# A change to a kernel

A Trainium2 kernel in raw Bass. Each change is traced through the code before it is run; then its result is given, and at the end why.

## The inputs

From the reference program:

~~~python
D_MODEL = 1024
BATCH = 1
SEQ = 1024
DEPTH = 2
POOL_WINDOWS = (2, 4, 8, 16)
N_POOL_GROUPS = 4
POOL_GROUP = D_MODEL // N_POOL_GROUPS
HEAD_DIM = 64
N_HEADS = D_MODEL // HEAD_DIM
N_KV_HEADS = 4
GROUP_SIZE = N_HEADS // N_KV_HEADS
N_BRANCH = 3
CMP_LEN = 32
CMP_STRIDE = 16
CMP_HIDDEN = 4 * HEAD_DIM
SLC_LEN = 64
N_SEL = 4
WINDOW = 256
Q_BLOCK = 128
FORCED_SCORE = 1.0e4
N_BUCKETS = 32
MAX_DISTANCE = 128
D_FF = (7 * D_MODEL) // 2
N_EXPERTS = 8
TOP_K = 2
EPS = 1e-6
NEG = -1e30
TINY = 1e-30
kernel_name = "yoco_pool_nsa_moe_hybrid"
_drawn_inputs = setup_inputs
def setup_inputs(seed: int = 0) -> dict:
    key = jax.random.key(seed)
    ks = iter(jax.random.split(key, 32))
    f32 = jnp.float32
    def nrm(shape, fan_in):
        return jax.random.normal(next(ks), shape, f32) * (fan_in ** -0.5)
    def gain(shape):
        return 1.0 + 0.05 * jax.random.normal(next(ks), shape, f32)
    n_a = DEPTH // 2
    n_b = DEPTH - n_a
    n_dense = (DEPTH + 1) // 2
    n_moe = DEPTH // 2
    HD = N_HEADS * HEAD_DIM
    return {
        "x": jax.random.normal(next(ks), (BATCH, SEQ, D_MODEL), f32),
        "rel_bias": 0.5 * jax.random.normal(next(ks), (N_BUCKETS, N_HEADS), f32),
        "norm_mix": gain((DEPTH, D_MODEL)),
        "norm_ffn": gain((DEPTH, D_MODEL)),
        "pool_w": nrm((n_a, N_POOL_GROUPS, POOL_GROUP, POOL_GROUP), POOL_GROUP),
        "pool_scale": gain((n_a, D_MODEL)),
        "norm_kv": gain((D_MODEL,)),
        "w_kv": nrm((D_MODEL, 2 * N_BRANCH * N_KV_HEADS * HEAD_DIM), D_MODEL),
        "g_k": gain((N_BRANCH, HEAD_DIM)),
        "cmp_pos": 0.1 * jax.random.normal(next(ks), (2, CMP_LEN, HEAD_DIM), f32),
        "cmp_w1": nrm((2, CMP_LEN * HEAD_DIM, CMP_HIDDEN), CMP_LEN * HEAD_DIM),
        "cmp_w2": nrm((2, CMP_HIDDEN, HEAD_DIM), CMP_HIDDEN),
        "w_qg": nrm((n_b, D_MODEL, HD + N_BRANCH * N_HEADS), D_MODEL),
        "g_q": gain((n_b, HEAD_DIM)),
        "w_o": nrm((n_b, HD, D_MODEL), HD),
        "ffn_wg": nrm((n_dense, D_MODEL, D_FF), D_MODEL),
        "ffn_wu": nrm((n_dense, D_MODEL, D_FF), D_MODEL),
        "ffn_wd": nrm((n_dense, D_FF, D_MODEL), D_FF),
        "router": nrm((n_moe, D_MODEL, N_EXPERTS), D_MODEL),
        "moe_wg": nrm((n_moe, N_EXPERTS, D_MODEL, D_FF), D_MODEL),
        "moe_wu": nrm((n_moe, N_EXPERTS, D_MODEL, D_FF), D_MODEL),
        "moe_wd": nrm((n_moe, N_EXPERTS, D_FF, D_MODEL), D_FF),
    }
def setup_inputs(seed=0):
    import zlib
    import numpy as np
    out = dict(_drawn_inputs(seed))
    spreads = {}
    factors = {'norm_kv': 2.702, 'g_k': 4.384, 'g_q': 4.023}
    for name, (base, spread) in spreads.items():
        noise = np.random.default_rng([zlib.crc32(name.encode()), seed]).standard_normal(out[name].shape)
        drawn = base * np.exp(spread * noise) if base else spread * noise
        out[name] = __import__('jax').numpy.asarray(drawn.astype(out[name].dtype))
    for name, factor in factors.items():
        out[name] = (out[name] * factor).astype(out[name].dtype)
    return out
~~~

## The kernel

This version passes the check below. Parts that the changes do not touch are left out, as marked.

~~~python
import concourse.bass as bass
from concourse import mybir
from contextlib import ExitStack, contextmanager
F32, F32R, I32, U32 = mybir.dt.float32, mybir.dt.float32r, mybir.dt.int32, mybir.dt.uint32
ALU, ACT, AX = mybir.AluOpType, mybir.ActivationFunctionType, mybir.AxisListType
SEQ, TILES, EPS = 1024, 8, 1e-6
N_GRP, GRP = 4, 256
N_EXP = 8
N_HEADS, N_KV, DH = 16, 4, 64
N_BUCKETS = 32
NEG, LOWEST = -1e30, -3.0e38
NEAR, CB = 384, 120
# ... lines 13 to 20 left out
def phase_semaphores(nc):
    taken = []
    def new(name):
        taken.append(nc.alloc_semaphore(name))
# ... lines 25 to 28 left out
P = 128
# ... lines 30 to 38 left out
def swiglu_jobs(nc, name, wgu, wd, jobs, n_jobs, gather, y_rows, ident, widths):
    with ExitStack() as ctx:
        new_semaphore = ctx.enter_context(phase_semaphores(nc))
        def sb(n, shape, dt=F32):
            return ctx.enter_context(nc.sbuf_tensor(f"{name}_{n}", shape, dt))
# ... lines 44 to 71 left out
        s_tr, s_tr_hi, s_tr_lo = sem("tr_done"), sem("tr_hi_done"), sem("tr_lo_done")
# ... lines 73 to 108 left out
        def _(pool):
# ... lines 110 to 114 left out
            with pool.Fori(0, job_count(pool)) as j:
                pool.wait_ge(s_tr, j * KT + KT)
# ... lines 117 to 126 left out
        def _(act):
            def tr_hi(j1):
                for k in range(KT):
                    act.wait_ge(s_tr, j1 * KT + (k + 1))
# ... lines 131 to 177 left out
        def _(dve):
# ... lines 179 to 187 left out
            with dve.Fori(0, job_count(dve)) as j:
                def job(tiles):
                    W = tiles * P
                    unit = 12 // tiles
# ... lines 192 to 206 left out
                    def add_y(q):
                        for u in range(2 * tiles):
                            t, h = u // 2, u % 2
                            dve.wait_ge(s_yready, (j * NG + q) * 24 + (48 + unit * (u + 1)))
                            dve.wait_ge(s_yadded, (j * NG + q) * 24 + unit * (u + 1))
                            dve.tensor_tensor(yacc[:, t, h * 512:(h + 1) * 512], yacc[:, t, h * 512:(h + 1) * 512],
                                              y_ps[u % 4][:, :], ALU.add).then_inc(s_yadded, unit)
# ... lines 214 to 242 left out
        def _(pe):
            pe.sem_inc(s_gu, 2)
            pe.sem_inc(s_yready, 48)
            def transpose_rows(j1):
                pe.wait_ge(s_rows, j1 * 16 * CAP + 16 * CAP)
                for k in range(KT):
# ... lines 249 to 252 left out
                    last.then_inc(s_tr, 1)
            transpose_rows(0)
            with pe.Fori(0, job_count(pe)) as j:
                def job(tiles):
                    W = tiles * P
                    unit = 12 // tiles
                    def gate_up(n, s):
# ... lines 260 to 262 left out
                        for half, (out, done) in enumerate(((gate_ps[s], s_gate), (up_ps[s], s_gu))):
# ... lines 264 to 269 left out
                    def down(q, b):
# ... lines 271 to 273 left out
                        for u in range(2 * tiles):
                            t, h = u // 2, u % 2
                            out = y_ps[u % 4][:, :]
                            pe.wait_ge(s_yadded, Q * 24 + (24 + unit * max(u - 3, 0)))
                            for a in range(GROUP):
                                rows = slice(t * P, (t + 1) * P)
                                cols = slice(h * 512, (h + 1) * 512)
# ... lines 281 to 284 left out
                            last.then_inc(s_yready, unit)
# ... lines 286 to 308 left out
def row_rstd(pool, chain, rstd, sums, width, minus_half):
    chain.step(pool.tensor_scalar(rstd, sums, 1.0 / width, EPS, ALU.mult, ALU.add))
# ... lines 311 to 323 left out
def pool_mixer(nc, x, gain_mix, gain_ffn, pool_scale, pool_w, bands, x_mid, h_ffn):
    with ExitStack() as ctx:
        new_semaphore = ctx.enter_context(phase_semaphores(nc))
        def sb(n, shape, dt=F32):
            return ctx.enter_context(nc.sbuf_tensor(f"pool_{n}", shape, dt))
# ... lines 329 to 370 left out
        def _(pool):
            pool.memset(minus_half[:, :], -0.5).then_inc(s_half, 1)
            pool.wait_ge(s_half, 1)
            def tile(i, s):
                chain = Chain(pool, s_pool, i * 2)
                for half in range(2):
                    col = slice(2 * half + s, 2 * half + s + 1)
# ... lines 378 to 404 left out
        def _(dve):
            dve.wait_ge(s_const, 80)
            def tile(i, s):
# ... lines 408 to 418 left out
                dve.tensor_tensor(mid[s][:, :], mid[s][:, :], xt[s][:, :], ALU.add).then_inc(s_mid, 1)
# ... lines 420 to 448 left out
def add_norm(nc, name, a, b, gain, x_out, h_out, ident, xt_hi=None, xt_lo=None, router=None, logits=None):
    with ExitStack() as ctx:
        new_semaphore = ctx.enter_context(phase_semaphores(nc))
        def sb(n, shape, dt=F32):
            return ctx.enter_context(nc.sbuf_tensor(f"{name}_{n}", shape, dt))
# ... lines 454 to 527 left out
        def _(dve):
            if n_const:
                dve.wait_ge(s_const, 16 * n_const)
            def tile(i, s):
# ... lines 532 to 534 left out
                dve.tensor_tensor(xt[s][:, :], at[s][:, :], bt[s][:, :], ALU.add).then_inc(s_x, 1)
# ... lines 536 to 569 left out
def project(nc, name, xt_hi, xt_lo, w, w_gain, n_chunks, out):
    C = 512
    with ExitStack() as ctx:
        new_semaphore = ctx.enter_context(phase_semaphores(nc))
        def sb(n, shape, dt=F32):
            return ctx.enter_context(nc.sbuf_tensor(f"{name}_{n}", shape, dt))
# ... lines 576 to 652 left out
        def _(pe):
            pe.sem_inc(s_first_half, 1)
            pe.sem_inc(s_ready, 1)
            with pe.Fori(0, n_chunks) as c:
                for half in range(2):
                    pe.wait_ge(s_lo, c * 2 + half + 3)
                    for i in range(TILES):
                        if half == 0:
                            pe.wait_ge(s_copied, c * TILES + (i + 1))
                        for k in range(HK):
                            kk = half * HK + k
                            rows = slice(i * P, (i + 1) * P)
# ... lines 665 to 672 left out
def split_heads(nc, qkv, k_gain, ident, kt, qt_dram, gates):
    NH = N_HEADS + 2 * N_KV
    with ExitStack() as ctx:
        new_semaphore = ctx.enter_context(phase_semaphores(nc))
        def sb(n, shape, dt=F32):
            return ctx.enter_context(nc.sbuf_tensor(f"heads_{n}", shape, dt))
# ... lines 679 to 695 left out
        s_sq, s_ss, s_rs, s_norm, s_hi, s_lo, s_tr, s_out = (
# ... lines 697 to 726 left out
        def _(act):
            act.wait_ge(s_gate, 16)
            act.activation(gate_raw[:, :, :], gate_raw[:, :, :], ACT.Exp, scale=-1.0).then_inc(s_gate_exp, 1)
            def tile(i, s):
# ... lines 731 to 735 left out
                if begun(i, 1):
                    act.wait_ge(s_tr, i * 3)
# ... lines 738 to 740 left out
                for half in range(2):
                    act.wait_ge(s_tr, i * 3 + half + 1)
# ... lines 743 to 745 left out
                act.wait_ge(s_tr, i * 3 + 3)
# ... lines 747 to 752 left out
        def _(dve):
            dve.wait_ge(s_gate_exp, 1)
            chain = Chain(dve, s_chain, 0)
            chain.step(dve.tensor_scalar(gate_raw[:, :, :], gate_raw[:, :, :], 1.0, None, ALU.add))
            chain.step(dve.reciprocal(gates[:, :, :], gate_raw[:, :, :]))
            dve.wait_ge(s_const, 16)
            def tile(i, s):
                dve.wait_ge(s_sq, i + 1)
                dve.tensor_reduce(ss[s][:, :], squares[:, :, :], AX.X, ALU.add).then_inc(s_ss, 1)
# ... lines 762 to 773 left out
        def _(pe):
            def tile(i, s):
# ... lines 776 to 778 left out
                for half in range(2):
                    for h in range(8):
                        last = pe.transpose(q_ps[half][:, h, :], qst[:, half * 8 + h, :, :].rearrange("p a d -> p (a d)").bitcast(F32), ident)
                    last.then_inc(s_tr, 1)
# ... lines 783 to 787 left out
                last.then_inc(s_tr, 1)
            pairs(pe, tile)
def compress_keys(nc, qkv, pos, w1, w2, kc_gain, ident, kct, vc):
    NBL = 64
    with ExitStack() as ctx:
        new_semaphore = ctx.enter_context(phase_semaphores(nc))
        def sb(n, shape, dt=F32):
            return ctx.enter_context(nc.sbuf_tensor(f"cmp_{n}", shape, dt))
# ... lines 796 to 803 left out
        blk = [sb(f"blk{s}", [P, N_KV, NBL]) for s in range(2)]
        hidT = [sb(f"hidT{s}", [P, 2, N_KV, NBL]) for s in range(2)]
        kc = sb("kc", [NBL, N_KV, DH])
        sq = sb("sq", [NBL, N_KV, DH])
        ss = sb("ss", [NBL, N_KV])
        minus_half = sb("minus_half", [NBL, N_KV])
        kg = sb("kg", [NBL, DH])
        kst = sb("kst", [NBL, N_KV, 2, DH])
        t_ps = [ctx.enter_context(nc.psum_tensor(f"cmp_t{s}", [P, MP], F32)) for s in range(4)]
        h_ps = [ctx.enter_context(nc.psum_tensor(f"cmp_h{s}", [P, N_KV, NBL], F32)) for s in range(2)]
        o_ps = [ctx.enter_context(nc.psum_tensor(f"cmp_o{s}", [NBL, N_KV, DH], F32)) for s in range(2)]
        s_const, s_z, s_half, s_zero = sem("const"), sem("z"), sem("half"), sem("zero")
        s_tr, s_zt, s_blk, s_h, s_hid, s_o, s_fin = (sem(n) for n in ("tr", "zt", "blk", "h", "hid", "o", "fin"))
# ... lines 817 to 821 left out
        def _(sp):
# ... lines 823 to 831 left out
            sp.dma_start(kg[:, :], kc_gain.to_broadcast([NBL, DH])).then_inc(s_const, 16)
# ... lines 833 to 841 left out
        def _(act):
            for z in range(2):
                for g in range(N_KV):
                    act.wait_ge(s_tr, z * N_KV + g + 1)
# ... lines 846 to 854 left out
            for g in range(N_KV):
                for copy in range(2):
                    act.copy(kct[:, g, copy * NBL:(copy + 1) * NBL], t_ps[g][:, 0:NBL]).then_inc(s_fin, 1)
            act.wait_ge(s_fin, 2 * N_KV)
        @block.vector
        def _(dve):
# ... lines 861 to 863 left out
            for z in range(2):
                for l in range(16):
# ... lines 866 to 868 left out
                    dve.tensor_scalar(blk[l % 2][:, :, :], zt[z][:, :, l:l + 8 * (NBL - 1) + 1:8], posT[:, z, l:l + 1], None,
                                      ALU.add).then_inc(s_blk, 1)
# ... lines 871 to 876 left out
            dve.tensor_reduce(ss[:, :], sq[:, :, :], AX.X, ALU.add).then_inc(s_ss, 1)
            dve.wait_ge(s_rs, 1)
            chain.step(dve.tensor_tensor(kc[:, :, :], kc[:, :, :],
                                         ss[:, :].rearrange("p (h a) -> p h a", a=1).to_broadcast([NBL, N_KV, DH]), ALU.mult))
            dve.tensor_tensor(kc[:, :, :], kc[:, :, :],
                              kg[:, :].rearrange("p (a d) -> p a d", a=1).to_broadcast([NBL, N_KV, DH]), ALU.mult).then_inc(s_norm, 1)
        @block.tensor
        def _(pe):
            pe.wait_ge(s_z, 16 * 2 * (MP // P) * N_KV)
            for z in range(2):
                for g in range(N_KV):
# ... lines 888 to 891 left out
                    last.then_inc(s_tr, 1)
# ... lines 893 to 914 left out
            for g in range(N_KV):
                last = pe.transpose(t_ps[g][:, 0:NBL], kst[:, g, :, :].rearrange("p a d -> p (a d)"), ident[0:NBL, 0:NBL])
            last.then_inc(s_ktr, 1)
def bias_tables(nc, rel_bias, onehot, win_mask, vec_dram, win, cmpb):
    NB1 = N_BUCKETS + 1
    with ExitStack() as ctx:
# ... lines 921 to 930 left out
        def _(sp):
# ... lines 932 to 941 left out
            for a in range(8):
                sp.dma_start(cmpb[16 * a:16 * a + 16, :, :], phases[:, :, 7 - a:7 - a + CB]).then_inc(s_out, 16)
            sp.wait_ge(s_out, 16 * (P + 9))
        @block.vector
        def _(dve):
            dve.memset(tab[N_BUCKETS:NB1, :], NEG).then_inc(s_neg, 1)
            for n, (a, b) in enumerate(spans):
# ... lines 949 to 951 left out
        def _(pe):
            pe.wait_ge(s_in, 32)
            pe.wait_ge(s_neg, 1)
            for n, (a, b) in enumerate(spans):
                pe.matmul(ps[n][:, 0:b - a], tab[:, :], hot[:, a:b], start=True, stop=True).then_inc(s_mm, 1)
def attend(nc, qkv, qt_dram, kt, kct, vc, gates, win, cmpb, sel_const, row_valid, ident, ot_dram):
    with ExitStack() as ctx:
        new_semaphore = ctx.enter_context(phase_semaphores(nc))
        def sb(n, shape, dt=F32):
            return ctx.enter_context(nc.sbuf_tensor(f"att_{n}", shape, dt))
        def sem(n):
            return new_semaphore(f"att_{n}")
        R = N_HEADS // N_KV
        NBL, NSB = 64, 16
        vs, vw = sb("vs", [P, TILES, N_KV * DH]), sb("vw", [P, TILES, N_KV * DH])
        qt = [sb(f"qt{s}", [P, N_HEADS, P], F32R) for s in range(2)]
        p_slc = [sb(f"p_slc{s}", [P, R, SEQ]) for s in range(2)]
        p_win = [sb(f"p_win{s}", [P, R, 3 * P]) for s in range(2)]
        p_cmp = [sb(f"p_cmp{s}", [P, N_HEADS, NBL]) for s in range(2)]
        shares = sb("shares", [P, N_HEADS, NBL])
        near = [sb(f"near{s}", [P, 2 * P]) for s in range(2)]
        pt = [sb(f"pt{s}", [P, R, P]) for s in range(4)]
        ot = [sb(f"ot{s}", [P, 2, P]) for s in range(2)]
        mx, neg_max, sums, scale = sb("mx", [P, 8, 2]), sb("neg_max", [P, 8]), sb("sums", [P, 8]), sb("scale", [P, 8])
        c_mx, c_rs = sb("c_mx", [P, N_HEADS]), sb("c_rs", [P, N_HEADS])
        c_scale = [sb(f"c_scale{s}", [P, N_HEADS]) for s in range(2)]
        group_p = sb("group_p", [P, N_KV, NBL])
        imp, pick, top = sb("imp", [P, N_KV, NSB]), sb("pick", [P, N_KV, NSB]), sb("top", [P, N_KV])
        sel = [sb(f"sel{s}", [P, N_KV, NSB]) for s in range(2)]
        consts = sb("consts", [P, 2 * TILES + 1, NSB])
        valid = sb("valid", [P, 1])
        s_ps = [ctx.enter_context(nc.psum_tensor(f"att_s{s}", [P, SEQ], F32)) for s in range(2)]
        t_ps = [ctx.enter_context(nc.psum_tensor(f"att_t{s}", [P, R, P], F32)) for s in range(2)]
        o_ps = [ctx.enter_context(nc.psum_tensor(f"att_o{s}", [P, 512], F32)) for s in range(2)]
        s_const, s_qt = sem("const"), [sem(f"qt{s}") for s in range(2)]
        s_scores, s_sread, s_negmax, s_exp, s_scale, s_slc_scaled, s_win_scaled = (
            sem(n) for n in ("scores", "sread", "negmax", "exp", "scale", "slc_scaled", "win_scaled"))
        s_cready, s_cexp, s_cscale, s_cscaled, s_sel, s_near = (
            sem(n) for n in ("cready", "cexp", "cscale", "cscaled", "sel", "near"))
# ... lines 991 to 1000 stand in the diff
            return ([("cmp", 0, 0)] + [("win", (t - i + 2) * P, t) for t in range(w0, i + 1)]
                    + [("slc", t * P, t) for t in range(i + 1)])
        first_pt = [0]
        for u in range(4 * TILES):
            first_pt.append(first_pt[-1] + len(key_tiles(u)))
        def part(u, b0):
            n, b = len(key_tiles(u)), max(b0, 2)
            return range(first_pt[u] + n * (b - 2) // 6, first_pt[u] + n * (b - 1) // 6) if b0 >= 2 else range(0)
        @block.sync
        def _(sp):
            sp.dma_start(vs[:, :, :], qkv[:, 768:1024].rearrange("(i p) n -> p i n", p=P)).then_inc(s_const, 16)
            sp.dma_start(vw[:, :, :], qkv[:, 1280:1536].rearrange("(i p) n -> p i n", p=P)).then_inc(s_const, 16)
            sp.dma_start(consts[:, :, :], sel_const).then_inc(s_const, 16)
            sp.dma_start(valid[:, :], row_valid).then_inc(s_const, 16)
            def load_q(i):
                sp.dma_start(qt[i % 2][:, :, :].bitcast(F32), qt_dram[i * P:(i + 1) * P, :].rearrange("p (h t) -> p h t", t=P)
                             ).then_inc(s_qt[i % 2], 16)
            load_q(0)
# ... lines 1019 to 1027 stand in the diff
                sp.wait_ge(s_ot_out[s], 16 * 2 * TILES)
        @block.gpsimd
        def _(pool):
            def scale_cmp(i):
                pool.wait_ge(s_cscale, i + 1)
                pool.tensor_tensor(p_cmp[i % 2][:, :, :], p_cmp[i % 2][:, :, :],
                                   c_scale[i % 2][:, :].rearrange("p (h a) -> p h a", a=1).to_broadcast([P, N_HEADS, NBL]),
                                   ALU.mult).then_inc(s_cscaled, 1)
            def near_bias(u, r):
                i, g = divmod(u, 4)
                n = (u - 8) * R + r
                pool.wait_ge(s_sel, i - 1)
                if n >= 2:
                    v, q = divmod(n - 2, R)
                    pool.wait_ge(s_sread, unit_step(v + 8, 2 * q) + 1)
                pool.tensor_tensor(near[n % 2][:, :].rearrange("p (b c) -> p b c", c=DH),
                                   win[:, 4 * g + r, P:3 * P].rearrange("p (b c) -> p b c", c=DH),
                                   sel[i % 2][:, g, 2 * i - 2:2 * i + 2].rearrange("p (b a) -> p b a", a=1).to_broadcast([P, 4, DH]),
                                   ALU.add).then_inc(s_near, 1)
            def scale_win(k):
                u, b = divmod(k, 8)
# ... lines 1049 to 1054 stand in the diff
                    for b in range(8):
                        if i >= 2 and b % 2 == 0:
# ... lines 1057 to 1064 stand in the diff
            def copy_pt(m):
                act.wait_ge(s_tr, m + 1)
                if m >= 4:
                    act.wait_ge(s_pv, m - 3)
                rows = NBL if m in first_pt else P
                act.copy(pt[m % 4][0:rows, :, :], t_ps[m % 2][0:rows, :, :]).then_inc(s_pt_act, 1)
            def scale_slc(k):
                u, b = divmod(k, 8)
                p = p_slc[u % 2][:, b // 2, 0:(u // 4 + 1) * P]
                act.wait_ge(s_scale, k + 1)
                act.mul(p, p, scale[:, k % 8:k % 8 + 1]).then_inc(s_slc_scaled, 1)
            def copy_out(u):
                act.wait_ge(s_pv, first_pt[u + 1])
                if u >= 2:
                    act.wait_ge(s_ot_out[u % 2], 16 * (u // 2))
                act.copy(ot[u % 2][:, :, :], o_ps[u % 2][:, 0:2 * P].rearrange("p (a q) -> p a q", a=2)).then_inc(s_oevac, 1)
            def values_part(u, b):
                for m in part(u, b):
                    if m == first_pt[u] + 1 and u >= 1:
# ... lines 1084 to 1094 stand in the diff
                            p = p_slc[u % 2][:, b // 2, 0:(i + 1) * P]
                        else:
                            p = p_win[u % 2][:, b // 2, max(0, 2 - i) * P:3 * P]
                        act.wait_ge(s_negmax, k + 1)
                        act.activation(p, p, ACT.Exp, bias=neg_max[:, k % 8:k % 8 + 1],
                                       accum_out=sums[:, k % 8:k % 8 + 1]).then_inc(s_exp, 1)
                        if b % 2 == 0 and k >= 2:
                            scale_slc(k - 2)
                        if u:
                            values_part(u - 1, b)
            scale_slc(8 * 4 * TILES - 2)
            for b in range(8):
                values_part(4 * TILES - 1, b)
            copy_out(4 * TILES - 1)
        @block.vector
        def _(dve):
            dve.wait_ge(s_const, 64)
            chain = Chain(dve, s_chain, 0)
            def bc(ap, n):
                return ap.rearrange("p (h a) -> p h a", a=1).to_broadcast([P, ap.shape[1], n])
            def copy_pt(m):
                dve.wait_ge(s_tr, m + 1)
                if m >= 4:
                    dve.wait_ge(s_pv, m - 3)
                rows = NBL if m in first_pt else P
                dve.tensor_copy(pt[m % 4][0:rows, :, :], t_ps[m % 2][0:rows, :, :]).then_inc(s_pt_dve, 1)
            def finish(k):
                u, b = divmod(k, 8)
                i, g = divmod(u, 4)
                dve.wait_ge(s_exp, k + 1)
                if k >= 8:
                    dve.wait_ge(s_win_scaled if b % 2 else s_slc_scaled, (k - 8) // 2 + 1)
                c = slice(k % 8, k % 8 + 1)
# ... lines 1128 to 1149 stand in the diff
                if i == 0:
                    chain.step(dve.tensor_scalar(c_rs[:, :], c_rs[:, :], valid[:, 0:1], None, ALU.mult))
                if i >= 2:
                    chain.step(dve.tensor_tensor(shares[:, :, :], pc[:, :, :], bc(c_rs[:, :], NBL), ALU.mult))
# ... lines 1154 to 1161 stand in the diff
                chain.step(dve.tensor_reduce(imp[:, :, :], fours[:, :, :, 0:3], AX.X, ALU.add))
                chain.step(dve.scalar_tensor_tensor(out=imp[:, :, :], in0=fours[:, :, :, 3], scalar=0.5, in1=imp[:, :, :],
                                                    op0=ALU.mult, op1=ALU.add))
                chain.step(dve.scalar_tensor_tensor(out=imp[:, :, 1:NSB], in0=fours[:, :, 0:NSB - 1, 3], scalar=0.5,
                                                    in1=imp[:, :, 1:NSB], op0=ALU.mult, op1=ALU.add))
                def per_group(row):
                    return consts[:, row:row + 1, :].to_broadcast([P, N_KV, NSB])
                chain.step(dve.tensor_tensor(imp[:, :, :], imp[:, :, :], per_group(i), ALU.add))
                chain.step(dve.tensor_reduce(top[:, :], imp[:, :, :], AX.X, ALU.max))
                chain.step(dve.tensor_tensor(pick[:, :, :], imp[:, :, :], bc(top[:, :], NSB), ALU.is_equal))
                chain.step(dve.tensor_tensor(pick[:, :, :], pick[:, :, :], per_group(2 * TILES), ALU.mult))
                chain.step(dve.tensor_reduce(top[:, :], pick[:, :, :], AX.X, ALU.max))
                chain.step(dve.tensor_tensor(pick[:, :, :], pick[:, :, :], bc(top[:, :], NSB), ALU.is_equal))
                chain.step(dve.tensor_tensor(pick[:, :, :], pick[:, :, :], per_group(TILES + i), ALU.add))
                dve.tensor_scalar(sel[i % 2][:, :, :], pick[:, :, :], 1.0, -NEG, ALU.subtract, ALU.mult).then_inc(s_sel, 1)
                dve.wait_ge(s_sel, i - 1)
            def add_bias(u, b):
                i, g = divmod(u, 4)
                r, k, n = b // 2, 8 * u + b, unit_step(u, b)
                c = k % 8
                ps = s_ps[n % 2]
                dve.wait_ge(s_scores, n + 1)
                if u >= 2 and b == 0:
                    dve.wait_ge(s_tr, first_pt[u - 1])
                h = 4 * g + r
                if b % 2 or i < 2:
                    if b % 2:
                        lo = max(0, 2 - i) * P
                        out, keys = p_win[u % 2][:, r, lo:3 * P], 3 * P - lo
                    else:
                        keys = (i + 1) * P
                        out = p_slc[u % 2][:, r, 0:keys]
                    dve.tensor_tensor_reduce(out, ps[:, 0:keys], win[:, h, 3 * P - keys:3 * P], 1.0, LOWEST,
                                             ALU.add, ALU.max, mx[:, c, 0:1]).then_inc(s_sread, 1)
                    dve.wait_ge(s_sread, n + 1)
                    dve.tensor_scalar(neg_max[:, c:c + 1], mx[:, c, 0:1], -1.0, None, ALU.mult).then_inc(s_negmax, 1)
                else:
                    far = (i - 1) * P
                    out = p_slc[u % 2][:, r, :]
                    chain.step(dve.tensor_tensor_reduce(
                        out[:, 0:far].rearrange("p (b c) -> p b c", c=DH), ps[:, 0:far].rearrange("p (b c) -> p b c", c=DH),
                        bc(sel[i % 2][:, g, 0:2 * i - 2], DH), 1.0, LOWEST, ALU.add, ALU.max, mx[:, c, 0:1]))
                    m = (u - 8) * R + r
                    dve.wait_ge(s_near, m + 1)
                    dve.tensor_tensor_reduce(out[:, far:far + 2 * P], ps[:, far:far + 2 * P], near[m % 2][:, :], 1.0, LOWEST,
                                             ALU.add, ALU.max, mx[:, c, 1:2]).then_inc(s_sread, 1)
# ... lines 1208 to 1221 stand in the diff
                                    copy_pt(m)
            finish(8 * 4 * TILES - 2)
            finish(8 * 4 * TILES - 1)
            for b in range(8):
                for m in part(4 * TILES - 1, b):
                    if m % 2:
                        copy_pt(m)
        @block.tensor
        def _(pe):
            pe.wait_ge(s_const, 64)
            def free_scores(n):
                if n >= 2:
                    pe.wait_ge(s_sread, n - 1)
            def cmp_scores(i, g):
                n = cmp_step(i, g)
                free_scores(n)
                for r in range(R):
                    last = pe.matmul(s_ps[n % 2][:, r * P:(r + 1) * P], qt[i % 2][:, 4 * g + r, :].bitcast(F32), kct[:, g, :],
                                     start=True, stop=True)
                last.then_inc(s_scores, 1)
            def scores(u, b):
                i, g = divmod(u, 4)
                n = unit_step(u, b)
                free_scores(n)
                q = qt[i % 2][:, 4 * g + b // 2, :]
                t0 = max(0, i - 2) * P if b % 2 else 0
                for c0 in range(t0, (i + 1) * P, 512):
                    c1 = min(c0 + 512, (i + 1) * P)
                    for hl in range(2):
                        last = pe.matmul(s_ps[n % 2][:, c0 - t0:c1 - t0], q, kt[:, 4 * (b % 2) + g, hl, c0:c1],
                                         start=(hl == 0), stop=(hl == 1))
                last.then_inc(s_scores, 1)
            def of(m):
                u = max(x for x in range(4 * TILES) if first_pt[x] <= m)
                return u, key_tiles(u)[m - first_pt[u]]
            def transpose_p(m):
                u, (branch, col, t) = of(m)
                i, g = divmod(u, 4)
                if branch == "cmp":
                    pe.wait_ge(s_cscaled, i + 1)
                    pe.wait_ge(s_slc_scaled, 4 * u + 4)
                    pe.wait_ge(s_win_scaled, 4 * u + 4)
                if m >= 2:
                    pe.wait_ge(s_pt_dve if m % 2 else s_pt_act, m // 2)
                for r in range(R):
                    if branch == "cmp":
                        last = pe.transpose(t_ps[m % 2][0:NBL, r, :], p_cmp[i % 2][:, 4 * g + r, :], ident)
                    else:
                        p = (p_win if branch == "win" else p_slc)[u % 2]
                        last = pe.transpose(t_ps[m % 2][:, r, :], p[:, r, col:col + P], ident)
                last.then_inc(s_tr, 1)
            def values(m):
                u, (branch, col, t) = of(m)
                g = u % 4
                pe.wait_ge(s_pt_dve if m % 2 else s_pt_act, m // 2 + 1)
                start, stop = m == first_pt[u], m + 1 == first_pt[u + 1]
                if start and u >= 2:
                    pe.wait_ge(s_oevac, u - 1)
                rows = NBL if branch == "cmp" else P
                v = vc[:, g, :] if branch == "cmp" else (vw if branch == "win" else vs)[:, t, g * DH:(g + 1) * DH]
                for parity in range(2):
                    last = pe.matmul(o_ps[u % 2][parity * DH:(parity + 1) * DH, 0:2 * P].rearrange("p (a q) -> p a q", a=2), v,
                                     pt[m % 4][0:rows, parity:R:2, :], start=start, stop=stop)
                last.then_inc(s_pv, 1)
# ... lines 1286 to 1305 stand in the diff
        new_semaphore = ctx.enter_context(phase_semaphores(nc))
        raw = [ctx.enter_context(nc.sbuf_tensor(f"split_raw{s}", [P, SEQ], F32)) for s in range(2)]
        s_in = [new_semaphore(f"split_in{s}") for s in range(2)]
        s_hi, s_lo = (new_semaphore(f"split_{n}") for n in ("hi", "lo"))
        block = ctx.enter_context(nc.Block())
        @block.sync
        def _(sp):
            for k in range(KT):
                if k >= 2:
                    sp.wait_ge(s_lo, k - 1)
                sp.dma_start(raw[k % 2][:, :], src[:, k, :]).then_inc(s_in[k % 2], 16)
        @block.scalar
        def _(act):
            for k in range(KT):
                act.wait_ge(s_in[k % 2], 16 * (k // 2 + 1))
                act.copy(xt_hi[:, k, :], raw[k % 2][:, :]).then_inc(s_hi, 1)
        @block.vector
        def _(dve):
            for k in range(KT):
                dve.wait_ge(s_hi, k + 1)
                dve.tensor_tensor(xt_lo[:, k, :], raw[k % 2][:, :], xt_hi[:, k, :], ALU.subtract).then_inc(s_lo, 1)
def route(nc, logits, consts, before, token_ids, slots, weights, jobs, slot_tokens):
    E2 = 2 * N_EXP
    NR = MAX_JOBS + 1
    with ExitStack() as ctx:
        new_semaphore = ctx.enter_context(phase_semaphores(nc))
        def sb(n, shape, dt=F32):
            return ctx.enter_context(nc.sbuf_tensor(f"route_{n}", shape, dt))
        def sem(n):
            return new_semaphore(f"route_{n}")
        te = [P, TILES, N_EXP]
        con = sb("con", [P, ROUTE_CONSTS])
        lower, ones = sb("lower", [P, P]), sb("ones", [P, P])
        ids, zero = sb("ids", [P, TILES], I32), sb("zero", [P, SLOT_TILES], I32)
        rest, hit, tmp = sb("rest", te), sb("hit", te), sb("tmp", te)
# ... lines 1341 to 1350 left out
        order, square = sb("order", [P, E2]), sb("square", [P, E2, E2])
# ... lines 1352 to 1392 left out
        def _(dve):
# ... lines 1394 to 1400 left out
            def reduce(out, a, op=ALU.add):
                chain.step(dve.tensor_reduce(out, a, AX.X, op))
            def best(out, values, top):
                reduce(top, values, ALU.max)
                do(hit[:, :, :], values, last(top, N_EXP), ALU.is_equal)
# ... lines 1406 to 1410 left out
            chain.step(dve.scalar_tensor_tensor(out=rest[:, :, :], in0=first[:, :, :], scalar=LOWEST, in1=logits[:, :, :],
                                                op0=ALU.mult, op1=ALU.add))
            best(second[:, :, :], rest[:, :, :], top[1][:, :])
            dve.tensor_tensor(both[:, :, :], first[:, :, :], second[:, :, :], ALU.add).then_inc(s_both, 1)
            dve.tensor_tensor(low[:, :], top[1][:, :], top[0][:, :], ALU.subtract).then_inc(s_low, 1)
            dve.wait_ge(s_exp, 1)
            chain.step(dve.tensor_scalar(low[:, :], ratio[:, :], 1.0, None, ALU.add))
# ... lines 1418 to 1422 left out
            for i in range(1, TILES):
                do(ahead[:, i, :], ahead[:, i - 1, :], counts[:, i - 1, :], ALU.add)
            do(total[:, :], ahead[:, TILES - 1, :], counts[:, TILES - 1, :], ALU.add)
            do(ahead[:, :, :], r_ps[:, :, :], ahead[:, :, :], ALU.add)
# ... lines 1427 to 1429 left out
            chain.step(dve.scalar_tensor_tensor(out=odd[:, :], in0=tiles[:, :], scalar=CAP + 1.0, in1=odd[:, :],
                                                op0=ALU.is_equal, op1=ALU.add))
            do(tiles[:, :], tiles[:, :], odd[:, :], ALU.add)
# ... lines 1433 to 1435 left out
            chain.step(dve.scalar_tensor_tensor(out=ahead[:, :, :], in0=mid(base[:, :], TILES), scalar=float(P), in1=ahead[:, :, :],
                                                op0=ALU.mult, op1=ALU.add))
            for choice, hot in enumerate((first, second)):
# ... lines 1439 to 1444 left out
            reduce(order[:, :], square[:, :, :])
            do(at[:, :, :], mid(order[:, :], NR), last(const("record"), E2), ALU.is_equal)
            do(at[:, :, :], at[:, :, :], mid(have[:, :, :].rearrange("p e c -> p (e c)"), NR), ALU.mult)
            chain.step(dve.tensor_copy(field[:, 0, :, :], const("expert").rearrange("p (e c) -> p e c", c=2)))
            do(field[:, 1, :, :], last(base[:, :], 2), const("skip").rearrange("p (e c) -> p e c", c=2), ALU.add)
# ... lines 1450 to 1456 left out
def combine(nc, x, y, slots, weights, out):
    with ExitStack() as ctx:
# ... lines 1459 to 1463 left out
        s_out = [new_semaphore(f"comb_out{s}") for s in range(S)]
# ... lines 1465 to 1474 left out
        def _(pool):
            for i in range(TILES):
# ... lines 1477 to 1479 left out
                for choice, yt in enumerate((y1, y2)):
# ... lines 1481 to 1484 left out
        def _(dve):
            for i in range(TILES):
# ... lines 1487 to 1489 left out
                for choice, yt in enumerate((y1, y2)):
                    dve.scalar_tensor_tensor(out=xt[s][:, :], in0=yt[s][:, :], scalar=weights[:, choice, i:i + 1], in1=xt[s][:, :],
                                             op0=ALU.mult, op1=ALU.add).then_inc(s_sum, 1)
# ... lines 1493 to 1501 left out
def trunk(nc, x, onehot, rel_bias, gain_mix0, gain_ffn0, gain_ffn1, pool_w, pool_scale, chunk_gains, w_kvq, k_gains,
          cmp_pos, cmp_w1, cmp_w2, w_o, ffn_wgu, ffn_wd, router, moe_wgu, moe_wd, bands, identity, win_mask,
          sel_const, row_valid, route_const, before, token_ids, ffn_jobs, out):
    def dram(name, shape, dt=F32):
        return nc.dram_tensor(name, shape, dt, kind="Internal").ap()
# ... lines 1507 to 1514 left out
    with ExitStack() as whole:
        def sb(stack, name, shape, dt=F32):
            return stack.enter_context(nc.sbuf_tensor(name, shape, dt))
# ... lines 1518 to 1556 left out
        with ExitStack() as att:
# ... lines 1558 to 1566 left out
            cmpb = sb(att, "cmpb", [P, N_HEADS, CB])
            split_heads(nc, qkv, k_gain_dram[:, 0:2 * N_KV * DH], ident, kt, qt_dram, gates)
            compress_keys(nc, qkv, cmp_pos, cmp_w1, cmp_w2, k_gain_dram[:, 2 * N_KV * DH:(2 * N_KV + 1) * DH], ident, kct, vc)
            bias_tables(nc, rel_bias, onehot, win_mask, bias_vec, win, cmpb)
            attend(nc, qkv, qt_dram, kt, kct, vc, gates, win, cmpb, sel_const, row_valid, ident, ot_dram)
# ... lines 1572 to 1581 left out
        def expert_rows(pool, j, base, stage, ids, s_ids, s_rows):
            with nc.allow_non_contiguous_dma(reason="one token number a partition and tile"):
# ... lines 1584 to 1609 left out
def shape_constants():
# ... lines 1611 to 1613 left out
    def put(first, dist):
        last = N_BUCKETS - 1
        for c, (d, b) in enumerate(zip(dist, rel_bucket(dist))):
# ... lines 1617 to 1625 left out
    for g, w in enumerate((2, 4, 8, 16)):
# ... lines 1627 to 1656 left out
def kernel(x, rel_bias, norm_mix, norm_ffn, pool_w, pool_scale, norm_kv, w_kv, g_k, cmp_pos, cmp_w1, cmp_w2, w_qg, g_q,
# ... lines 1658 to 1686 left out
    for name in _INS:
        v = np.ascontiguousarray(arrays[name])
        ins[f"in_{name}"] = v
        args.append(nc.dram_tensor(f"in_{name}", v.shape, mybir.dt.from_np(v.dtype), kind="ExternalInput").ap())
    out = nc.dram_tensor("out_x", [SEQ, D], F32, kind="ExternalOutput").ap()
# ... lines 1692 to 1694 left out
~~~

## The check

Each version is built for the chip and then run in the instruction-level simulator with its race detector on. The run must end, and the outputs must be finite and agree with the reference within bounds. A version can fail by a data race, a semaphore race, a deadlock, NaN or inf, wrong values, a read of memory that it has not written, or a refusal by the build. The simulator fills memory that was never written with NaN and refuses most reads of bytes that still belong to an earlier tile.

## Change 1, to the kernel above

~~~diff
--- before.py
+++ after.py
@@ -991,10 +991,17 @@
         s_tr, s_pt_act, s_pt_dve, s_pv, s_oevac = (sem(n) for n in ("tr", "pt_act", "pt_dve", "pv", "oevac"))
         s_chain, s_ot_out = sem("chain"), [sem(f"ot_out{s}") for s in range(2)]
         block = ctx.enter_context(nc.Block())
+        order = [("cmp", 0, g) for g in range(N_KV)]
+        for u in range(4 * TILES):
+            for b in range(8):
+                order.append(("unit", u, b))
+                if u % 4 == 1 and b % 2 and u // 4 + 1 < TILES:
+                    order.append(("cmp", u // 4 + 1, b // 2))
+        number = {step: n for n, step in enumerate(order)}
         def cmp_step(i, g):
-            return 36 * i + g
+            return number["cmp", i, g]
         def unit_step(u, b):
-            return 36 * (u // 4) + 4 + 8 * (u % 4) + b
+            return number["unit", u, b]
         def key_tiles(u):
             i = u // 4
             w0 = max(0, i - 2)
@@ -1019,9 +1026,9 @@
             load_q(1)
             for u in range(4 * TILES):
                 i, g = divmod(u, 4)
-                if g == 0 and 1 <= i < TILES - 1:
-                    sp.wait_ge(s_scores, 36 * i)
-                    load_q(i + 1)
+                if g == 2 and i + 2 < TILES:
+                    sp.wait_ge(s_scores, unit_step(4 * i + 3, 7) + 1)
+                    load_q(i + 2)
                 sp.wait_ge(s_oevac, u + 1)
                 sp.dma_start(ot_dram[:, 2 * g:2 * g + 2, i * P:(i + 1) * P], ot[u % 2][:, :, :]).then_inc(s_ot_out[u % 2], 16)
             for s in range(2):
@@ -1049,6 +1056,7 @@
                 p = p_win[u % 2][:, b // 2, max(0, 2 - u // 4) * P:3 * P]
                 pool.wait_ge(s_scale, k + 1)
                 pool.tensor_scalar(p, p, scale[:, k % 8:k % 8 + 1], None, ALU.mult).then_inc(s_win_scaled, 1)
+            scale_cmp(0)
             for i in range(TILES):
                 for g in range(N_KV):
                     u = 4 * i + g
@@ -1057,8 +1065,8 @@
                             near_bias(u, b // 2)
                         if b % 2 and 8 * u + b >= 2:
                             scale_win(8 * u + b - 2)
-                        if g == 0 and b == 0:
-                            scale_cmp(i)
+                        if g == 2 and b == 2 and i + 1 < TILES:
+                            scale_cmp(i + 1)
             scale_win(8 * 4 * TILES - 1)
         @block.scalar
         def _(act):
@@ -1084,11 +1092,15 @@
                         copy_out(u - 1)
                     if m % 2 == 0:
                         copy_pt(m)
-            for i in range(TILES):
+            def exp_cmp(i):
                 act.wait_ge(s_cready, i + 1)
                 act.activation(p_cmp[i % 2][:, :, :], p_cmp[i % 2][:, :, :], ACT.Exp).then_inc(s_cexp, 1)
+            exp_cmp(0)
+            for i in range(TILES):
                 for g in range(N_KV):
                     u = 4 * i + g
+                    if g == 2 and i + 1 < TILES:
+                        exp_cmp(i + 1)
                     for b in range(8):
                         k = 8 * u + b
                         if b % 2 == 0:
@@ -1128,22 +1140,21 @@
                 chain.step(dve.reciprocal(sums[:, c], sums[:, c]))
                 at = (4 * g + b // 2) * 3 + 1 + b % 2
                 dve.tensor_tensor(scale[:, c], sums[:, c], gates[:, i, at:at + 1], ALU.mult).then_inc(s_scale, 1)
-            def compressed(i):
+            def cmp_bias(i, g):
+                n = cmp_step(i, g)
+                dve.wait_ge(s_scores, n + 1)
+                if i >= 2 and g == 0:
+                    dve.wait_ge(s_tr, first_pt[4 * (i - 1)])
+                hs = slice(4 * g, 4 * g + 4)
+                dve.tensor_tensor(p_cmp[i % 2][:, hs, :], s_ps[n % 2][:, 0:4 * P].rearrange("p (r c) -> p r c", c=P)[:, :, 0:NBL],
+                                  cmpb[:, hs, 56 - 8 * i:56 - 8 * i + NBL], ALU.add).then_inc(s_sread, 1)
+            def cmp_max(i):
                 pc = p_cmp[i % 2]
-                for g in range(N_KV):
-                    n = cmp_step(i, g)
-                    dve.wait_ge(s_scores, n + 1)
-                    if i >= 2 and g == 0:
-                        dve.wait_ge(s_tr, first_pt[4 * (i - 1)])
-                    hs = slice(4 * g, 4 * g + 4)
-                    dve.tensor_tensor(pc[:, hs, :], s_ps[n % 2][:, 0:4 * P].rearrange("p (r c) -> p r c", c=P)[:, :, 0:NBL],
-                                      cmpb[:, hs, 56 - 8 * i:56 - 8 * i + NBL], ALU.add).then_inc(s_sread, 1)
                 dve.wait_ge(s_sread, cmp_step(i, 3) + 1)
                 chain.step(dve.tensor_reduce(c_mx[:, :], pc[:, :, :], AX.X, ALU.max))
                 dve.tensor_tensor(pc[:, :, :], pc[:, :, :], bc(c_mx[:, :], NBL), ALU.subtract).then_inc(s_cready, 1)
-                if i:
-                    finish(8 * 4 * i - 2)
-                    finish(8 * 4 * i - 1)
+            def cmp_scale(i):
+                pc = p_cmp[i % 2]
                 dve.wait_ge(s_cexp, i + 1)
                 chain.step(dve.tensor_reduce(c_rs[:, :], pc[:, :, :], AX.X, ALU.add))
                 chain.step(dve.reciprocal(c_rs[:, :], c_rs[:, :]))
@@ -1154,8 +1165,6 @@
                     dve.wait_ge(s_cscaled, i - 1)
                 dve.tensor_tensor(c_scale[i % 2][:, :], c_rs[:, :],
                                   gates[:, i, :].rearrange("p (h b) -> p h b", b=3)[:, :, 0], ALU.mult).then_inc(s_cscale, 1)
-                if i >= 2:
-                    select_blocks(i)
             def select_blocks(i):
                 chain.step(dve.tensor_reduce(group_p[:, :, :], shares[:, :, :].rearrange("p (g r) c -> p g c r", r=R), AX.X, ALU.add))
                 fours = group_p[:, :, :].rearrange("p g (j c) -> p g j c", c=4)
@@ -1208,14 +1217,26 @@
                     dve.wait_ge(s_sread, n + 1)
                     dve.tensor_scalar(neg_max[:, c:c + 1], mx[:, c, 0:1], mx[:, c, 1:2], -1.0, ALU.max, ALU.mult
                                       ).then_inc(s_negmax, 1)
+            for g in range(N_KV):
+                cmp_bias(0, g)
+            cmp_max(0)
+            cmp_scale(0)
             for i in range(TILES):
-                compressed(i)
                 for g in range(N_KV):
                     u = 4 * i + g
                     for b in range(8):
                         add_bias(u, b)
-                        if b >= 2 or g:
+                        if b >= 2 or u:
                             finish(8 * u + b - 2)
+                        if i + 1 < TILES:
+                            if g == 1 and b % 2:
+                                cmp_bias(i + 1, b // 2)
+                            if g == 1 and b == 7:
+                                cmp_max(i + 1)
+                            if g == 2 and b == 1:
+                                cmp_scale(i + 1)
+                            if g == 2 and b == 4 and i + 1 >= 2:
+                                select_blocks(i + 1)
                         if u:
                             for m in part(u - 1, b):
                                 if m % 2:
@@ -1286,20 +1307,23 @@
             def values_part(u, b):
                 for m in part(u, b):
                     transpose_p(m)
-                    if m:
-                        values(m - 1)
-            for i in range(TILES):
-                pe.wait_ge(s_qt[i % 2], 16 * (i // 2 + 1))
-                for g in range(N_KV):
-                    cmp_scores(i, g)
-                for g in range(N_KV):
-                    u = 4 * i + g
-                    for b in range(8):
-                        scores(u, b)
-                        if u:
-                            values_part(u - 1, b)
+                    if m >= 2:
+                        values(m - 2)
+            waiting = None
+            for kind, x, y in order:
+                if kind == "cmp":
+                    if y == 0:
+                        pe.wait_ge(s_qt[x % 2], 16 * (x // 2 + 1))
+                    cmp_scores(x, y)
+                else:
+                    scores(x, y)
+                if waiting:
+                    values_part(*waiting)
+                waiting = (x - 1, y) if kind == "unit" and x else None
+            values_part(*waiting)
             for b in range(8):
                 values_part(4 * TILES - 1, b)
+            values(first_pt[-1] - 2)
             values(first_pt[-1] - 1)
 def split_rows(nc, src, xt_hi, xt_lo):
     with ExitStack() as ctx:
~~~

### Trace

1. Hunks in order.
- `order`/`number` replace the closed forms of `cmp_step` and `unit_step`, which index `s_ps[n % 2]` and the counts of `s_scores` and `s_sread`.
- SP: `load_q(i + 2)` moves to g==2, behind a new `s_scores` count; touches `qt`, `s_qt`.
- Pool: `scale_cmp(0)` first, then `scale_cmp(i + 1)` at g==2, b==2; `p_cmp`, `c_scale`, `s_cscaled`.
- ACT: `exp_cmp(i + 1)` before the b loop of g==2; `s_cready`, `s_cexp`.
- DVE: `compressed` splits into `cmp_bias`, `cmp_max`, `cmp_scale`; its two `finish` calls and its `select_blocks` call go.
- DVE main loop: the pieces are placed in units g==1 and g==2; the `finish` condition becomes `b >= 2 or u`.
- PE: loop over `order`, `values_part` delayed by one step, `values` lagging by two.

2. Numbering. Tile 0 cmp gives n=0..3; unit 0 gives 4..11; unit 1 gives b0=12, b1=13, cmp(1,0)=14, b2=15, b3=16, cmp(1,1)=17, up to b7=22, cmp(1,3)=23; unit 2 starts at 24. Does DVE consume in that order? It runs `add_bias(u, b)`, then `cmp_bias(i + 1, b // 2)` at g==1 with b odd: 12, 13, 14, 15, 16, 17. Each step increments `s_sread` once, in the add, in the compressed bias, or in the second of the two reductions. For i=7 neither list has cmp entries. `free_scores(n)` waits `s_sread >= n - 1`, so steps 0..n-2 have been read, and slot n%2 is free. The two `s_ps` tensors are 4 KiB each, two whole banks, so PE writing n+1 beside DVE reading n shares no bank. The numbering agrees.

3. `qt`. `load_q(i + 2)` overwrites `qt[i % 2]`. Its wait, `unit_step(4 * i + 3, 7) + 1`, is the last score step of tile i; cmp(i, *) is earlier. MATMULs complete in program order by the Trainium skill's TensorE page, so the count covers all reads. PE waits `16 * (x // 2 + 1)` at cmp(x,0): x=2 needs 32 on `s_qt[0]`, given by `load_q(2)` after unit 3. cmp(2,0) comes after unit 5 b1. The last load is i=5, tile 7. Can SP stall in a cycle? At u=2 it has passed only `s_oevac` 2, met by `copy_out(1)` in unit 3. Holding the store of u=4i+2 until unit 4i+3 is scored blocks only `copy_out(4i+4)`, which comes in unit 4i+6. No cycle, and at most one load per semaphore is unconsumed when the next is issued.

4. `p_cmp` reuse. `cmp_bias(i', 0)` writes `p_cmp[i' % 2]`, last read by transposes of tile i'-2. Wait: `s_tr >= first_pt[4 * (i' - 1)]`, all transposes of units below 4(i'-1). For i'=2 it is `first_pt[4]`, units 0..3. Is this reachable at unit 5, b1? VP(3,7) (`values_part(3, 7)`) is issued on PE after scores(5,0). PE order there: scores(4,7), VP(3,6), scores(5,0), VP(3,7), scores(5,1). DVE at unit 4 b7 copies the odd m of that part, ACT the even ones, neither waiting on unit 5's cmp. It is reached. i'=1 is the first use of slot 1.

5. The compressed chain. `cmp_max(i + 1)` at g==1, b==7 waits `cmp_step(i + 1, 3) + 1`, the increment just issued (24 for tile 1), so its inputs have landed. The subtract raises `s_cready`; ACT `exp_cmp` waits i+2 of it at g==2; DVE `cmp_scale` waits `s_cexp`; Pool waits `s_cscale`. The reads of `pc` by the sum and by `shares` are `chain.step`s before the `s_cscale` increment, so Pool's in-place multiply follows them. `c_scale[i % 2]` has its `s_cscaled >= i - 1` wait in the kept lines. PE's cmp transpose waits `s_cscaled >= i + 1`. `shares` is written at b1, read at b4 of the same unit, by the same chain. `c_rs`, `c_mx` are DVE-only. The body of Chain is not printed; its step count simply follows issue order.

6. `sel`. `select_blocks(i + 1)` at tile i, g==2 overwrites `sel[(i + 1) % 2]`, read in tile i-1 by Pool's `near_bias` and DVE's `add_bias`. DVE waited `s_near` for every such unit in tile i-1, and its own reads were chain steps. First: i+1=2 raises `s_sel` to 1; Pool in tile 2 waits i-1=1. Last: tile 7 waits 6, given by the six calls 2..7. Ordered.

7. `finish`. Unit 0 b0, b1 give none; b2 gives finish(0); u=1 b0 gives finish(6); u=4 b0 gives finish(30), formerly in `compressed`. The two final calls give 254 and 255. Each k once. The `neg_max` and `sums` column k%8 is rewritten at k; finish(k-8) ran at step k-6, behind `s_exp`. Pool's `scale_win` and ACT's `scale_slc(k - 2)` are at matching steps.

8. PE delayed parts. Could a scores step ahead of VP(u-1,b) deadlock? scores n+1 needs step n-1 read, which DVE passed before `copy_pt` at step n. VP(u-1,2) begins with a cmp transpose needing `s_slc_scaled` and `s_win_scaled` 4u: DVE finish(8u-1) at b1, Pool at b1, ACT at b0. At unit 5 b7, cmp(2,3) is scored after VP(4,6), whose copies DVE made at b6; `cmp_bias` at b7 then proceeds, then the copies for VP(4,7). ACT's `exp_cmp` comes after those. `add_bias(u, 0)` waits `s_tr >= first_pt[u - 1]`, given by VP(u-2,7) after scores(u,0) or after cmp 3; scores(u,0) itself needs only step n-2.

9. Lag two. transpose(m), then values(m-2). copy_pt(m) waits `s_pv >= m - 3`, that is values(m-4), issued after transpose(m-2): already ahead. transpose(m) overwrites `t_ps[m % 2]` after copy m-2, by `m // 2` of the right semaphore. `copy_out(u - 1)` sits at m=F+1, F=`first_pt[u]`, and waits values(F-1), issued after transpose(F+1), which needs copy F-1, made earlier. Had it sat at m=F it would have stuck; the printed test is `first_pt[u] + 1`. Every unit has at least 3 tiles. values(F) with start waits `s_oevac >= u - 1`, from `copy_out(u - 2)`, one unit earlier. The o_ps pair is one bank each, alternating by unit. Tail: the last m is M-1, giving values(M-3); then M-2 and M-1 are called. The `waiting` pair after the loop is (30, 7), issued.

10. Pool. At g==2: b0 near, b1 scale_win, b2 near then `scale_cmp(i + 1)`. It waits DVE's `cmp_scale` at b1, which waits ACT's `exp_cmp` and `s_cscaled` i. DVE at b2 needs the near already issued ahead of it. `near_bias` waits `s_sread` at `unit_step(v + 8, 2 * q) + 1`, which uses the new numbering and names a step before the current one. No circle. DVE operands are unchanged in kind: one PSUM input, the rest SBUF from partition 0.

11. Weighing. No fault survives. The riskiest new access is the early write of `p_cmp[(i + 1) % 2]` during tile i, closed by `dve.wait_ge(s_tr, first_pt[4 * (i - 1)])`; next is the two-step lag against `copy_out`, closed by `m == first_pt[u] + 1`. The arithmetic is unchanged, only its order across engines. The forecast is that it passes.

Verdict before the run: it passes the check (chance of passing: 90 in 100).

### Result

The version passed the check.

## Why change 1 passed

A near version deadlocked:

~~~text
DeadlockException: Deadlock detected!
simulate(): machine quiescent with 22 timeline(s) still parked — deadlock:
  core 0 I-10269: parked on SemWait { wait: SyncWait { sync_type: semaphore, id: 106, ant_name: Some("att_qt0"), wait_mode: sem_ge_imm, wait_value: Some(32), wait_reg: None }, receive_overhead_ns: 12 }
  core 0 I-4779: parked on SemWait { wait: SyncWait { sync_type: semaphore, id: 125, ant_name: Some("att_oevac"), wait_mode: sem_ge_imm, wait_value: Some(4), wait_reg: None }, receive_overhead_ns: 0 }
[cut]
~~~

From that version to this one:

~~~diff
--- before.py
+++ after.py
@@ -1027,7 +1027,7 @@
             for u in range(4 * TILES):
                 i, g = divmod(u, 4)
-                if g == 0 and 1 <= i < TILES - 1:
-                    sp.wait_ge(s_scores, unit_step(4 * i - 1, 7) + 1)
-                    load_q(i + 1)
+                if g == 2 and i + 2 < TILES:
+                    sp.wait_ge(s_scores, unit_step(4 * i + 3, 7) + 1)
+                    load_q(i + 2)
                 sp.wait_ge(s_oevac, u + 1)
                 sp.dma_start(ot_dram[:, 2 * g:2 * g + 2, i * P:(i + 1) * P], ot[u % 2][:, :, :]).then_inc(s_ot_out[u % 2], 16)
~~~

The easiest break was the reload of `qt`. PE now needs tile i+2's queries early: `order` puts cmp(2,0) after unit 5, b=1, where PE waits for 32 on `s_qt[0]`.

The near version issued that load at u=4, so SP first had to pass u=3's `sp.wait_ge(s_oevac, u + 1)`, which is 4. That count needs `copy_out(3)`, which ACT runs in unit 5 at m == `first_pt[4] + 1`. Its `s_pv` wait needs `values(first_pt[4] - 1)`, which PE issues after `transpose_p(first_pt[4] + 1)`, in `values_part(4, 4)`. On PE's queue that lies behind cmp(2,0), so the wait closes on itself. The message shows both ends: `att_qt0` at 32, likely PE, and `att_oevac` at 4, likely SP.

This version issues `load_q(i + 2)` at g == 2. For tile 2, SP has passed only `s_oevac` 2, met by `copy_out(1)` in unit 3. It then waits `unit_step(4 * i + 3, 7) + 1`, the last score step reading the old tile, so the overwrite stays ordered and the load precedes unit 5's need.

The deciding rule, from the code: no wait ahead of a load on SP's queue may need PE work that lies behind PE's wait for that load.

On a chip. No chip run of this version is shown, and a pass in the simulator leaves that open.

The trace in hindsight. The forecast was right. Step 3 decided it: `s_oevac` 2, `copy_out(1)` in unit 3 and cmp(2,0) after unit 5 b1 are all correct.

Step 8, "VP(u-1,2) begins with a cmp transpose", is false for tiles 0 and 1: with 3 and 5 key tiles `part(u, 2)` is empty and the cmp transpose falls at b=3.

Step 9, "Had it sat at m=F it would have stuck", is false by the printed waits: `values(F-1)` follows `transpose_p(F+1)`, which waits for copy F-1, made before `copy_out` (not run).

Step 5 left Chain's unprinted body open. The pass, with the race detector on, settles that and the `p_cmp` and `sel` reuse for the simulator.

To carry over. When work is moved earlier on one engine's queue, check that the load feeding it does not sit, on its own queue, behind a wait met only by work after the new position. Work out both positions by unit and semaphore count.
